# A change to a kernel

A Trainium2 kernel in raw Bass. Each change is traced through the code before it is run; then its result is given, and at the end why.

## The inputs

From the reference program:

~~~python
D_MODEL = 1024
BATCH = 1
SEQ = 256
DEPTH = 2
HEAD_DIM = 64
ROPE_DIM = HEAD_DIM // 4
ROPE_THETA = 500000.0
NORM_EPS = 1e-6
Q_BLOCK = 128
D_FF = 4 * D_MODEL
A_HEADS = 8
A_NOPE = HEAD_DIM - ROPE_DIM
A_KV_RANK = 256
IDX_HEADS = 8
IDX_DIM = 64
TOPK_MAX = 256
B_HEADS = 8
C_HEADS = 16
C_KV_GROUPS = 2
C_HPG = C_HEADS // C_KV_GROUPS
CMP_LEN = 32
CMP_STRIDE = 16
CMP_HIDDEN = 2 * HEAD_DIM
SEL_LEN = 64
SEL_N_MAX = 16
WINDOW = 512
N_BRANCH = 3
FORCE_SCORE = 1e4
AB_WIDTHS = (A_HEADS * HEAD_DIM, A_KV_RANK, ROPE_DIM, IDX_HEADS * IDX_DIM, IDX_DIM, IDX_HEADS,
             B_HEADS * HEAD_DIM, B_HEADS * HEAD_DIM, B_HEADS * HEAD_DIM, B_HEADS)
AB_IN = sum(AB_WIDTHS)
C_WIDTHS = (C_HEADS * HEAD_DIM,) + (C_KV_GROUPS * HEAD_DIM,) * 6 + (C_HEADS * N_BRANCH,)
C_IN = sum(C_WIDTHS)
MIX_WIDTH_AB = (A_HEADS + B_HEADS) * HEAD_DIM
MIX_WIDTH_C = C_HEADS * HEAD_DIM
N_EVEN = (DEPTH + 1) // 2
N_ODD = DEPTH // 2
DEPTH_2 = 1
N_MIXERS = 2
EXPAND = 2
EPS = 1e-6
def setup_inputs(seed=0):
    out = dict(first_inputs(seed))
    for name, value in second_inputs(seed + 1).items():
        if name != "x":
            out[name + "_2"] = value
    return out
def setup_inputs(seed=0):
    import zlib
    import numpy as np
    out = dict(_drawn_inputs(seed))
    spreads = {}
    factors = {'a_kv_norm': 8.0,
     'a_kidx_norm': 3.246,
     'c_b_gate': 4.165,
     'c_pe_k': 21.963,
     'c_pe_v': 8.0,
     'l0_norm_g_2': 3.899,
     'l0_q_norm_g_2': 8.0,
     'l0_k_norm_g_2': 8.0,
     'l0_lam_q1_2': 8.0,
     'l0_lam_k1_2': 8.0,
     'l0_lam_q2_2': 32.544,
     'l0_lam_k2_2': 26.04,
     'l0_head_norm_g_2': 23.799}
    for name, (base, spread) in spreads.items():
        noise = np.random.default_rng([zlib.crc32(name.encode()), seed]).standard_normal(out[name].shape)
        drawn = base * np.exp(spread * noise) if base else spread * noise
        out[name] = __import__('jax').numpy.asarray(drawn.astype(out[name].dtype))
    for name, factor in factors.items():
        out[name] = (out[name] * factor).astype(out[name].dtype)
    return out
~~~

## The kernel

This version passes the check below. Parts that the changes do not touch are left out, as marked.

~~~python
from contextlib import ExitStack
import numpy as np
import concourse.bass as bass
from concourse import mybir
F32 = mybir.dt.float32
F32R = mybir.dt.float32r
ALU = mybir.AluOpType
ACT = mybir.ActivationFunctionType
AX = mybir.AxisListType
P = 128
SEQ = 256
T = SEQ // P
D = 1024
KD = D // P
DFF = 4096
HD = 64
ROPE = 16
HALF = ROPE // 2
SCALE = HD ** -0.5
# ... lines 20 to 29 left out
C_HEADS = 16
CG = 2
HPG = C_HEADS // CG
# ... lines 33 to 36 left out
N_CMP = (SEQ - CMP_LEN) // CMP_STRIDE + 1
NJ = CMP_LEN // 2
# ... lines 39 to 49 left out
GW = 512
# ... lines 51 to 61 left out
U_CQ = U_C + 4
U_CMP = U_CQ + 4
# ... lines 64 to 90 left out
C_BM = C_CM + T * N_CMP
C_SLOPE = C_BM + HPG
C_HALF = C_SLOPE + L_HEADS
# ... lines 94 to 104 stand in the diff
    c = np.zeros((P, C_ALL), np.float32)
    q = np.arange(P)
    c[:, C_ID:C_ID + P] = np.eye(P)
# ... lines 108 to 112 left out
    for t, k0, nk in ((0, 0, P), (1, P, SEQ)):
# ... lines 114 to 119 left out
        seen = ends[None, :] <= tok[:, None]
# ... lines 121 to 134 left out
        self.eng, self.sem, self.n = eng, sem, 0
# ... lines 136 to 143 left out
    i, before = step
    return at(before * per + n, i, per)
def program(nc, x, stream, consts_d, cols_d, rows_d, sel_d, out):
    with ExitStack() as ctx:
        def sb(name, shape, dt=F32):
            return ctx.enter_context(nc.sbuf_tensor(name, shape, dt))
        def sem(name):
            return ctx.enter_context(nc.semaphore(name))
# ... lines 152 to 156 left out
        xh, xl = xhl[:, :, 0, :], xhl[:, :, 1, :]
        Y = sb("Y", [P, T, AB_IN])
        QK = sb("QK", [P, 21, SEQ])
# ... lines 160 to 163 left out
        col = sb("col", [P, COL_ALL])
# ... lines 165 to 183 left out
        st = sb("st", [P, 160])
# ... lines 185 to 195 left out
        acc = [ctx.enter_context(nc.psum_tensor(f"acc{i}", [P, 512], F32)) for i in range(4)]
        pair = [ctx.enter_context(nc.psum_tensor(f"pair{i}", [P, 512], F32)) for i in range(2)]
        ptp = ctx.enter_context(nc.psum_tensor("ptp", [P, 512], F32))
        misc = ctx.enter_context(nc.psum_tensor("misc", [P, 512], F32))
# ... lines 200 to 202 left out
        w_hi, w_lo, w_used = sem("w_hi"), sem("w_lo"), sem("w_used")
# ... lines 204 to 210 left out
        z_turned, z_act, z_dve = sem("z_turned"), sem("z_act"), sem("z_dve")
# ... lines 212 to 214 left out
        roped = sem("roped")
        a_stat, a_rstd = sem("a_stat"), sem("a_rstd")
# ... lines 217 to 223 stand in the diff
        s_scored, s_peaked, s_exped = sem("s_scored"), sem("s_peaked"), sem("s_exped")
        s_turned, s_copied, s_mixed = sem("s_turned"), sem("s_copied"), sem("s_mixed")
# ... lines 226 to 249 left out
        TK = ((0, 0, P), (1, P, SEQ))
# ... lines 251 to 268 left out
        def pe_group(pe, g, u0, n, w, k0=0, block_b=None, free=None, after=None, ready=None, close=True):
            for uu in range(n):
# ... lines 271 to 289 left out
                last.then_inc(w_used, 1)
                if after is not None:
                    after(uu)
        def pe_turn_block(pe, b, src, ccs=range(4)):
# ... lines 294 to 303 left out
        def pe_turn_z(pe, z, blocks, bank=None):
            bank = pair[z % 2] if bank is None else bank
            for c, tiles in enumerate(blocks):
                for t in range(T):
                    last = nc.tensor.transpose(bank[:, c * SEQ + t * P:c * SEQ + (t + 1) * P],
                                               tiles[t], ident)
            last.then_inc(z_turned, 1)
        def pe_scores(m, qi, ki, half, keys=None, moff=0):
            b = slice(64 * half, 64 * half + 64)
            for t, k0, nk in TK:
                last = nc.tensor.matmul(pair[m % 2][:, k0:k0 + nk], QK[b, qi, t * P:(t + 1) * P],
                                        QK[b, ki, 0:nk], start=True, stop=keys is None,
                                        skip_group_check=True)
# ... lines 317 to 333 left out
        def act_split(act, u, i=None):
            act.wait_ge(landed[u % RAW], at(16 * (u // RAW + 1), i, 16 * UPS // RAW))
            if u >= SPLIT:
                act.wait_ge(w_used, at(u - SPLIT + 1, i, UPS))
            nc.scalar.activation(wh[:, u % SPLIT, :], raw[:, u % RAW, :], ACT.Copy).then_inc(w_hi, 1)
        def dve_split(dve, u, i=None):
            dve.wait_ge(w_hi, at(u + 1, i, UPS))
            nc.vector.tensor_tensor(wl[:, u % SPLIT, :], raw[:, u % RAW, :],
                                    wh[:, u % SPLIT, :].bitcast(F32), ALU.subtract).then_inc(w_lo, 1)
        def act_turn_block(act, b, gain=None, ccs=range(4), k0=0):
            for cc in ccs:
# ... lines 345 to 347 left out
                src = pair[q % 2][:, :].rearrange("p (c s) -> p c s", c=2)
                if gain is None:
                    last = nc.scalar.activation(dst, src, ACT.Copy)
                else:
                    for c in range(2):
                        last = nc.scalar.activation(dst[:, c, :], src[:, c, :], ACT.Copy,
                                                    scale=col[:, gain + 2 * cc + c:gain + 2 * cc + c + 1])
                last.then_inc(hi_out, 1)
        def dve_turn_block(dve, b, gain=None, ccs=range(4), k0=0):
            for cc in ccs:
# ... lines 358 to 361 left out
                src = pair[q % 2][:, :].rearrange("p (c s) -> p c s", c=2)
# ... lines 363 to 380 left out
        def evac(eng, g, u_end, t, dst, scale, w, i=None, view=None):
            eng.wait_ge(w_used, at(u_end, i, UPS))
            src = acc[2 * (g % 2) + t][:, 0:w]
            if view is not None:
                src = view(src)
            if t == 0:
                nc.scalar.activation(dst, src, ACT.Copy, scale=scale[:, 0:1]).then_inc(ev_act, 1)
            else:
                nc.vector.tensor_scalar(dst, src, scale[:, 1:2], None, ALU.mult).then_inc(ev_dve, 1)
# ... lines 390 to 408 left out
        def head_pairs(c0, n=2):
# ... lines 410 to 415 left out
        AB_Z = ((pair[0], head_pairs(AQI)), (pair[1], head_pairs(AQI + 2 * P)),
                (ptp, [[kid[:, t, a, :] for t in range(T)] for a in range(2)]),
                (pair[0], head_pairs(AQ)), (pair[1], head_pairs(AQ + 2 * P)),
                (ptp, ka_pairs(0)), (misc, ka_pairs(2)),
                (pair[0], head_pairs(BQ)), (pair[1], head_pairs(BQ + 2 * P)),
                (ptp, head_pairs(BK)), (misc, head_pairs(BK + 2 * P)))
# ... lines 422 to 428 stand in the diff
        NZ_C = (len(c_blocks) + 1) // 2
        Z_L = Z_C + NZ_C
        def z_out(z, n, dst, scale=None, bank=None):
            bank = pair[z % 2] if bank is None else bank
            d, s = dst.rearrange("p c s -> p (c s)"), bank[:, 0:n * SEQ]
            if z % 2 == 0:
                ins = nc.scalar.activation(d, s, ACT.Copy, scale=1.0 if scale is None else scale)
            elif scale is None:
                ins = nc.vector.tensor_copy(d, s)
            else:
                ins = nc.vector.tensor_scalar(d, s, scale, None, ALU.mult)
            ins.then_inc((z_act, z_dve)[z % 2], 1)
        def z_free(eng, z):
            if z >= 2:
                eng.wait_ge((z_act, z_dve)[z % 2], z // 2)
# ... lines 444 to 457 left out
        kct = sml[:, 310:310 + CG * N_CMP]
        gx, gy = hr[0:CG * N_CMP, 0, :], hr[0:CG * N_CMP, 1, :]
        gk = sml[:, 450:480]
        gvr = hq[:, 0, 0:HPG * N_CMP]
# ... lines 462 to 485 left out
        def o_block(s, hd):
            return KD + 4 * (s % 2) + hd
        def o_bank(s, hd):
            return ptp[:, 0:SEQ] if s < FAST else (misc[:, SEQ:], pair[0][:, 0:SEQ], pair[1][:, 0:SEQ], pair[0][:, 0:SEQ])[hd]
        def o_turn_at(s):
            return (10, 12, 13, 15)
        block = ctx.enter_context(nc.Block())
# ... lines 493 to 500 stand in the diff
        def c_pt(st, a):
            return (pt, pt2)[st % 2][:, a, :]
# ... lines 503 to 509 left out
        def _(sp):
# ... lines 511 to 533 left out
        def _(pe):
            mm = nc.tensor.matmul
            def blocks(z0, blks, js, ready):
                for j in js:
                    ready(j)
                    z_free(pe, z0 + j)
                    pe_turn_z(pe, z0 + j, blks[2 * j:2 * j + 2])
# ... lines 541 to 543 left out
            def output_and_turn(g, u0, b, h0, behind):
                pe_group(pe, g, u0, 4, GW, block_b=b, after=behind)
                def turn(uu):
# ... lines 547 to 553 left out
            def mlp(f0, u0, b, h0, next_b, next_h0):
                def up(f, u, i=None, blocks_k=range(KD)):
# ... lines 556 to 569 left out
                    if blocks_k[-1] == KD - 1:
                        last.then_inc(w_used, 1)
# ... lines 572 to 581 left out
                def down(f, u, i=None):
                    down_ready(f, u, i)
                    down_part(f, u, 0)
                    down_part(f, u, 1).then_inc(w_used, 1)
# ... lines 586 to 589 left out
                for k in range(4):
                    mm(acc[k][:, :], zero[0:1, 0:P], zero[0:1, :], start=True, stop=False,
                       skip_group_check=True)
# ... lines 593 to 603 left out
                down_part(FT - 2, u, 1).then_inc(w_used, 1)
                down_part(FT - 1, u + 1, 1, (0,))
                turn_h(next_b, next_h0, 0)
                down_part(FT - 1, u + 1, 1, (1,)).then_inc(w_used, 1)
# ... lines 608 to 632 left out
            def forget_sums():
# ... lines 634 to 638 left out
                mm(misc[0:8, 384:512], lsg[:, 1, :], tri, start=False, stop=True,
                   skip_group_check=True).then_inc(pe_prep, 1)
# ... lines 641 to 650 left out
            def scores(st, q, keys, bias):
                if st >= 2:
                    pe.wait_ge(s_exped, 2 * (st - 1))
                banks = [c_bank(st, t).rearrange("p (a k) -> p a k", a=2) for t in range(T)]
                for t in range(T):
                    mm(banks[t], q[:, t * P:(t + 1) * P], keys[:, :, 0:(t + 1) * P],
                       start=True, stop=False, skip_group_check=True)
                for t in range(T):
                    bias(banks[t], t).then_inc(s_scored, 1)
            def causal(bank, t):
                return mm(bank[:, :, t * P:(t + 1) * P], idr[:, :], mskr[:, :, :], start=False, stop=True,
                          skip_group_check=True)
# ... lines 663 to 676 left out
            def ab_scores(st):
                if st < FOX:
                    def bias(bank, t):
                        n = (t + 1) * P
                        for a in range(2):
                            mm(bank[:, a, :], selr[:, 2 * st + a, :], decay[:, 0:n], start=False, stop=False,
                               skip_group_check=True)
                        return causal(bank, t)
                    scores(st, QK[:, B_QB + st, :], fox_keys(2 * st, 2), bias)
                else:
                    def bias(bank, t):
                        k0, n = TK[t][1:]
# ... lines 689 to 713 left out
            def between(u):
# ... lines 715 to 726 left out
                if u == U_KV + 1:
                    pe.wait_ge(z_act, 2)
                    pe.wait_ge(z_dve, 1)
# ... lines 730 to 747 left out
                if u == U_KB + 3:
                    pe.wait_ge(ev_act, left(G_KB))
                    pe.wait_ge(ev_dve, left(G_KB))
                    pe.wait_ge(z_act, 3)
                    pe.wait_ge(z_dve, 2)
# ... lines 753 to 761 left out
                if u == U_VB + 2:
# ... lines 763 to 765 left out
                    pe.wait_ge(z_act, 4)
                    pe.wait_ge(z_dve, 3)
# ... lines 768 to 783 left out
            def ab_output(uu):
# ... lines 785 to 787 left out
                if uu == 1:
                    pe.wait_ge(s_scaled, STEPS_AB)
# ... lines 790 to 792 left out
            def turn_compress(uu):
                if uu == 1:
                    pe.wait_ge(kv_doubled, 4)
                    for bank, v in ((ptp, kcd), (misc, vcd)):
                        for g in range(CG):
# ... lines 798 to 801 left out
                    last.then_inc(pe_prep, 1)
            pe_group(pe, G_C, U_C, 4, CQ, block_b=3, after=lambda uu: turn_rest(3, H_AB, uu))
# ... lines 804 to 810 stand in the diff
                u = U_CMP + k
                pe.wait_ge(w_lo, u + 1)
                for j in range(8):
                    ws = slice(j * P, (j + 1) * P)
                    c0 = (kv * NJ + uu * 8 + j) * CG * N_CMP
                    cs = slice(c0, c0 + CG * N_CMP)
                    last = mm3(misc[0:CG * N_CMP, kv * P:(kv + 1) * P], xw_h[:, cs], xw_l[:, cs],
                               wh[:, u % SPLIT, ws], wl[:, u % SPLIT, ws],
                               uu == 0 and j == 0, uu == 1 and j == 7)
                last.then_inc(w_used, 1)
                if k >= 2:
                    query_blocks(k - 2)
            def compressed(uu):
                n = CG * N_CMP
                if uu == 1:
                    pe.wait_ge(dve_prep, 8)
                    for kv in range(2):
                        last = nc.tensor.transpose(misc[:, 256 + kv * n:256 + (kv + 1) * n],
                                                   gy[:, kv * P:(kv + 1) * P], ident[0:n, 0:n])
                    last.then_inc(pe_prep, 1)
                if uu == 2:
# ... lines 832 to 845 stand in the diff
                if 0 <= it - 2 < STEPS_C:
# ... lines 847 to 854 stand in the diff
                if 0 <= it - 2 < STEPS_C:
                    turn_p(STEPS_AB + it - 2, 1)
                if 3 <= it < STEPS_C:
                    mix(STEPS_AB + it - 3, c_values(it - 3))
                if it == 3:
                    pe.wait_ge(q_roped, 6)
                    for j in (3, 4):
                        pe_turn_z(pe, Z_C + j, c_blocks[2 * j:2 * j + 2], acc[j - 1])
# ... lines 863 to 875 stand in the diff
                    pe.wait_ge(dve_prep, 11)
                    for k in range(4):
                        last = nc.tensor.transpose(acc[3][0:HPG * N_CMP, k * P:(k + 1) * P],
                                                   pc[:, k * HPG * N_CMP:(k + 1) * HPG * N_CMP], ident)
                    last.then_inc(pe_prep, 1)
                for at_it, t, half in ((10, 0, 1), (10, 1, 1), (12, 0, 0), (13, 1, 0)):
                    if it == at_it:
# ... lines 883 to 887 left out
                        mm(acc[2 + t][:, :], pct[:, k * P:(k + 1) * P], vcb[:, :],
                           start=True, stop=True, skip_group_check=True).then_inc(pe_prep, 1)
# ... lines 890 to 901 stand in the diff
            pe_group(pe, G_C + 3, U_CQ2, 4, GW, after=first_steps)
            for it in range(2, STEPS_C + 2):
                c_iter(it)
                if it == STEPS_C:
                    pe.wait_ge(dve_prep, 14)
                if it >= STEPS_C:
# ... lines 908 to 910 left out
            def c_output(uu):
# ... lines 912 to 915 left out
                if uu == 1:
                    pe.wait_ge(c_added, STEPS_C)
# ... lines 918 to 928 left out
            def l_scores(s, hd):
                if hd == 0:
                    pe.wait_ge(z_act, z_count(s, 2))
                    pe.wait_ge(z_dve, z_count(s, 3))
# ... lines 933 to 940 left out
            def l_mix(s, hd):
# ... lines 942 to 947 left out
                pe_pv(misc, pt[:, hd % 2, :], lambda c: Y[:, c, v0:v0 + VDIM], VDIM).then_inc(l_pv_done, 1)
# ... lines 949 to 960 left out
            def l_turn_heads(s, j0):
# ... lines 962 to 964 left out
                else:
                    pe.wait_ge(z_act, z_count(s, 0))
                    pe.wait_ge(z_dve, z_count(s, 1))
                for j in (j0, j0 + 1):
                    src = (j // 2) * GW + (j % 2) * 2 * P
# ... lines 970 to 1053 left out
        def _(act):
            s_ = nc.scalar
# ... lines 1056 to 1068 left out
            def exponentials(st):
# ... lines 1070 to 1073 left out
                for t in range(T):
                    act.wait_ge(s_peaked, 2 * st + t + 1)
                    for a in range(2):
                        n = (t + 1) * P
                        c0 = t * 2 * P + a * n
# ... lines 1079 to 1121 left out
            for cc in range(4):
# ... lines 1123 to 1126 left out
                for c in range(2):
                    k = 2 * cc + c
                    last = s_.activation(xh[:, k, :], opening[cc][:, c * SEQ:(c + 1) * SEQ], ACT.Copy,
                                         scale=col[:, G_ATTN0 + k:G_ATTN0 + k + 1])
# ... lines 1131 to 1139 left out
            def turned_out(z, dst, scale=1.0):
                act.wait_ge(z_turned, z + 1)
                s_.activation(dst.rearrange("p c s -> p (c s)"), AB_Z[z][0][:, :], ACT.Copy,
                              scale=scale).then_inc(z_act, 1)
            def even_keys(z, dst):
                act.wait_ge(z_turned, z + 1)
                s_.activation(dst, AB_Z[z][0][:, :].rearrange("p (c s) -> p c s", c=2), ACT.Copy,
                              scale=cst[:, C_HALF:C_HALF + 1]).then_inc(pad_act, 1)
            for u in range(U_ABO):
# ... lines 1149 to 1163 left out
                if u == U_QI + 1:
                    act.wait_ge(dve_prep, 1)
                    s_.activation(fe, fe, ACT.Exp, scale=-1.0).then_inc(act_c, 1)
                    act.wait_ge(act_c, 1)
                    s_.activation(fe, fe, ACT.Ln, bias=1.0).then_inc(act_prep, 1)
                if u == U_QI + 2:
                    act.wait_ge(c_turned, 1)
                    for c in range(2):
                        last = s_.activation(xh[:, KD + c, :], ptp[:, c * SEQ:(c + 1) * SEQ], ACT.Copy,
                                             scale=col[:, G_KVN + c:G_KVN + c + 1])
# ... lines 1174 to 1213 left out
            act.sem_inc(z_act, 2)
# ... lines 1215 to 1222 left out
            s_.activation(sml[:, 300:302], sml[:, 300:302], ACT.Exp).then_inc(lam_done, 1)
# ... lines 1224 to 1229 left out
            s_.activation(gate, gate, ACT.Tanh, scale=0.5).then_inc(act_prep, 1)
            split(U_CQ + 1 + LEAD)
            split(U_CQ + 2 + LEAD)
            act.wait_ge(dve_mid, 1)
# ... lines 1234 to 1243 stand in the diff
            for uu in range(1, 4):
                split(U_CK + uu + LEAD)
# ... lines 1246 to 1254 stand in the diff
                if 0 <= it - 2 < STEPS_C:
                    p_first(STEPS_AB + it - 2)
                if it - 1 < STEPS_C:
                    exponentials(STEPS_AB + it - 1)
                if it >= STEPS_C:
                    act_turn_block(act, 4, ccs=(it - STEPS_C,))
# ... lines 1261 to 1268 stand in the diff
                if it == 11:
# ... lines 1270 to 1275 stand in the diff
            act_sumsq(act, N_F, apart=True)
            for u in range(2):
# ... lines 1278 to 1299 left out
            def l_output_high(s, hd):
                act.wait_ge(l_o_turned, HPS * s + hd + 1)
                s_.activation(xh[:, o_block(s, hd), :], o_bank(s, hd), ACT.Copy, scale=gain_col).then_inc(l_o_hi, 1)
# ... lines 1303 to 1319 left out
            def project(s, u):
# ... lines 1321 to 1327 left out
                if u in (4, 8):
# ... lines 1329 to 1331 left out
                    s_.activation(spare(j), Y[:, :, j * GW:(j + 1) * GW], ACT.Square).then_inc(l_squared, 1)
                if u == (16 if s > 0 else 15):
                    act.wait_ge(ev_act, E0 + 4 * s + 4)
                    act.wait_ge(ev_dve, E0 + 4 * s + 4)
                    s_.activation(spare(2), Y[:, :, 3 * GW:4 * GW], ACT.Tanh, scale=0.5).then_inc(l_z_tanh, 1)
                for k, v in enumerate(z_turn_at(s)):
                    if u == v + 1:
                        j = 2 * k
                        act.wait_ge(z_turned, Z_L + 4 * s + j + 1)
# ... lines 1341 to 1363 left out
        def _(pool):
# ... lines 1365 to 1390 left out
            for t in range(T):
                g.tensor_copy(ka[:, t, :, 0:ROPE], Y[:, t, AKR:AKR + ROPE].unsqueeze(1)
                              .broadcast_to([P, 8, ROPE])).then_inc(roped, 1)
            pool.wait_ge(a_stat, 1)
            pc_.link(pool_rsqrt(rr(S_CKV), ss(S_CKV), KV_RANK, pc_.link))
            pool_rsqrt(rr(S_KI), ss(S_KI), HD, pc_.link).then_inc(a_rstd, 1)
# ... lines 1397 to 1403 left out
            def coefficients(st):
                pool.wait_ge(s_exped, 2 * st + 2)
                return g.tensor_tensor(c_stat(rs, st), c_stat(su, st),
                                       mone[:, 0:1].unsqueeze(2).broadcast_to([P, 2, T]), ALU.pow)
            for it in range(STEPS_AB):
# ... lines 1409 to 1416 stand in the diff
                    pool.wait_ge(ev_act, left(G_C + 1))
                    pool.wait_ge(ev_dve, left(G_C + 1))
                else:
                    pool.wait_ge(k_roped, 2)
                for t in range(T):
                    v = Y[:, t, c0:c0 + P].rearrange("p (g d) -> p g d", g=CG)
                    g.tensor_copy(dst[:, t].rearrange("p (g a) d -> p g a d", g=CG),
                                  v.unsqueeze(2).broadcast_to([P, CG, 2, HD])).then_inc(kv_doubled, 1)
            pool.wait_ge(dve_prep, 6)
            for it in range(STEPS_C + 3):
# ... lines 1427 to 1430 left out
                if it < STEPS_C:
                    s_ = STEPS_AB + it
# ... lines 1433 to 1436 left out
                if st >= 0:
                    pool.wait_ge(s_scaled, STEPS_AB + st + 1)
# ... lines 1439 to 1469 left out
            def table(s, hd):
# ... lines 1471 to 1474 left out
                g.tensor_tensor(tab(hd), dist, cst[:, c:c + 1].broadcast_to([P, KEYS]), ALU.mult).then_inc(l_table, 1)
# ... lines 1476 to 1503 left out
        def _(dve):
# ... lines 1505 to 1512 left out
            def residual_group(g, u0, n, half, i=None, ahead=True, scale=None):
# ... lines 1514 to 1516 left out
                dve.wait_ge(w_used, at(u0 + n, i, UPS))
                for t in range(T):
                    hs = h[:, t, half * 512:(half + 1) * 512]
                    if scale is None:
                        v_.tensor_tensor(hs, acc[2 * (g % 2) + t][:, :], hs, ALU.add).then_inc(h_done, 1)
# ... lines 1522 to 1524 left out
            def peaks(st):
                for t in range(T):
                    dve.wait_ge(s_scored, 2 * st + t + 1)
# ... lines 1528 to 1611 left out
            def idx_sums(y):
                dve.wait_ge(idx_relu, y + 1)
                for a in range(2):
# ... lines 1615 to 1617 left out
                    for t, k0, nk in TK:
                        c0 = t * 2 * P + a * nk
# ... lines 1620 to 1630 left out
            def turned_out(z, dst, scale=None):
# ... lines 1632 to 1635 left out
                else:
                    v_.tensor_scalar(d, AB_Z[z][0][:, :], scale, None, ALU.mult).then_inc(z_dve, 1)
            def odd_keys(z, dst):
                dve.wait_ge(z_turned, z + 1)
# ... lines 1640 to 1642 left out
            for u in range(U_ABO):
# ... lines 1644 to 1655 left out
                if u == U_QI + 2:
                    dve.wait_ge(act_prep, 1)
                    v_.scalar_tensor_tensor(out=lsg, in0=fl, scalar=0.0, in1=fe, op0=ALU.min,
                                            op1=ALU.subtract).then_inc(dve_prep, 1)
# ... lines 1660 to 1669 left out
                if u == U_QA + 1:
# ... lines 1671 to 1675 left out
                    v_.tensor_copy(kid[:, :, 1, HD:P], kid[:, :, 0, 0:HD]).then_inc(dve_prep, 1)
                if u == U_QA + 2:
                    dve.wait_ge(pe_prep, 1)
                    ch.link(v_.tensor_scalar(decay[0:B_HEADS, :], misc[0:B_HEADS, 256:512], -1.0, None, ALU.mult))
                    v_.scalar_tensor_tensor(out=decay[LOW:LOW + B_HEADS, :], in0=misc[0:B_HEADS, 256:512], scalar=-1.0,
                                            in1=decay[0:B_HEADS, :].bitcast(F32), op0=ALU.mult,
                                            op1=ALU.subtract).then_inc(decay_set, 1)
                    dve.wait_ge(decay_set, 1)
                    dve.sem_inc(dve_prep, 1)
                    v_.tensor_copy(idr[:, :], ident).then_inc(masks_set, 1)
                    v_.tensor_copy(mskr[:, :, :], caus[:, 0:P].unsqueeze(1).broadcast_to([P, 2, P])).then_inc(masks_set, 1)
# ... lines 1687 to 1734 left out
            dve.sem_inc(z_dve, 2)
# ... lines 1736 to 1742 left out
                dve_turn_block(dve, 3, G_ATTN1, (2 + uu,))
                split(U_C + uu + LEAD)
            dve.wait_ge(lam_done, 2)
# ... lines 1746 to 1751 stand in the diff
            dve.wait_ge(rstd_done, 3)
            evac(dve, G_C, U_C + 4, 1, Y[:, 1, 0:CQ], rr(N_A1), CQ)
# ... lines 1754 to 1764 left out
            for kv, bank in enumerate((ptp, misc)):
                for g in range(CG):
                    for a in range(2):
# ... lines 1768 to 1771 left out
                        c0 = kv * NJ * CG * N_CMP
# ... lines 1773 to 1780 left out
            v_.tensor_tensor(xw_l[:, :], xw[:, :], xw_h[:, :].bitcast(F32), ALU.subtract).then_inc(dve_prep, 1)
# ... lines 1782 to 1784 left out
            split(U_CMP + LEAD)
            dve.wait_ge(dve_prep, 7)
            dve.wait_ge(ev_act, left(G_C + 2))
            dve.wait_ge(ev_dve, left(G_C + 2))
# ... lines 1789 to 1796 stand in the diff
            ch.link(v_.tensor_scalar(gy, gy, 0.044715, 1.0, ALU.mult, ALU.add))
            v_.tensor_tensor(gy, gy, gx, ALU.mult).then_inc(dve_mid, 1)
# ... lines 1799 to 1805 left out
            v_.tensor_scalar(gk, misc[:, 256:256 + n], 0.5, None, ALU.mult)
            v_.tensor_scalar(gvr.rearrange("p (i c) -> p i c", c=n),
                             misc[:, 256 + n:256 + 2 * n].unsqueeze(1).broadcast_to([P, HPG // CG, n]), 0.5,
                             None, ALU.mult).then_inc(dve_prep, 1)
            split(U_CK + 2 + LEAD)
# ... lines 1811 to 1822 stand in the diff
            dve.wait_ge(ev_act, left(G_C + 3))
# ... lines 1824 to 1833 stand in the diff
            pct_t = [pc[:, t * NH * N_CMP:(t + 1) * NH * N_CMP].rearrange("p (h n) -> p h n", n=N_CMP)
                     for t in range(T)]
            pcall = pc[:, :].rearrange("p (h n) -> p h n", n=N_CMP)
            cm3 = cmx.rearrange("p (t h) -> p t h", t=T)
            over_keys = cmx.unsqueeze(2).broadcast_to([P, T * NH, N_CMP])
# ... lines 1839 to 1842 left out
            for it in range(STEPS_C + 2):
# ... lines 1844 to 1847 left out
                if 0 < it - 2 < STEPS_C:
                    p_second(STEPS_AB + it - 2)
                if it >= 3:
                    c_scaled(it - 3)
                if it >= STEPS_C:
                    dve_turn_block(dve, 4, ccs=(it - STEPS_C,))
# ... lines 1854 to 1861 stand in the diff
                                               .rearrange("p (h n) -> p h n", n=N_CMP),
                                               cst[:, C_CB + t * N_CMP:C_CB + (t + 1) * N_CMP].unsqueeze(1)
                                               .broadcast_to([P, NH, N_CMP]), ALU.add)
# ... lines 1865 to 1867 left out
                    v_.tensor_tensor(pcall, pcall, over_keys, ALU.subtract).then_inc(dve_mid, 1)
# ... lines 1869 to 1875 left out
                if it == 9:
                    dve.wait_ge(pe_prep, 6)
                    v_.tensor_copy(pct[:, :], acc[3][0:HPG * N_CMP, :]).then_inc(dve_prep, 1)
                if it in (12, 13):
                    t = it - 12
                    dve.wait_ge(pe_prep, 9 + t)
                    dve.wait_ge(c_added, 8)
# ... lines 1883 to 1888 stand in the diff
            for t in range(T):
                dve.wait_ge(sq_done, 5 + t)
# ... lines 1891 to 1945 left out
            def l_output_low(s, hd):
                dve.wait_ge(l_o_hi, HPS * s + hd + 1)
                k = o_block(s, hd)
                v_.scalar_tensor_tensor(out=xl[:, k, :], in0=o_bank(s, hd), scalar=gain_col,
                                        in1=xh[:, k, :].bitcast(F32), op0=ALU.mult, op1=ALU.subtract).then_inc(l_o_lo, 1)
# ... lines 1951 to 1979 left out
            def project(s, u):
# ... lines 1981 to 1992 left out
                for k, v in enumerate(z_turn_at(s)):
                    if u == v + 1:
                        j = 2 * k + 1
                        dve.wait_ge(z_turned, Z_L + 4 * s + j + 1)
# ... lines 1997 to 2001 left out
                if 0 < s < FAST and u in (17, 19):
                    if s == 1:
                        dve.wait_ge(h_done, H_F)
                    residual_group((u - 17) // 2, l_unit(s) + u - 1, 2, (u - 17) // 2, ahead=False,
                                   scale=rr(N_F) if s == 1 else None)
# ... lines 2007 to 2029 left out
            for half in range(2):
                if half == 0:
                    dve.wait_ge(l_half, HPS)
                else:
                    dve.wait_ge(w_used, UNITS)
                for t in range(T):
                    hs = h[:, t, half * 512:(half + 1) * 512]
                    v_.tensor_tensor(hs, acc[2 * half + t][:, :], hs, ALU.add).then_inc(h_done, 1)
# ... lines 2038 to 2075 left out
def kernel(**inputs):
# ... lines 2077 to 2082 left out
    assert stream.shape[0] == UNITS
    def chunks(v):
        return v.reshape(-1, P).T
# ... lines 2086 to 2092 stand in the diff
    rows = np.concatenate([a["ab_b_forget"][0], a["a_kidx_norm"][0], a["c_b_gate"][0].reshape(CG, HPG, 3).transpose(2, 1, 0).reshape(-1), a["l0_lam_q1_2"],
                           a["l0_lam_k1_2"], a["l0_lam_q2_2"], a["l0_lam_k2_2"], a["final_norm"]])
    rows = np.ascontiguousarray(np.broadcast_to(rows[None, :], (P, rows.shape[0])))
    arrays = {"x": np.ascontiguousarray(a["x"].reshape(T, P, D)), "stream": stream, "consts": constants(),
              "cols": cols, "rows": rows, "sel": selectors()}
# ... lines 2098 to 2103 left out
~~~

## The check

Each version is built for the chip and then run in the instruction-level simulator with its race detector on. The run must end, and the outputs must be finite and agree with the reference within bounds. A version can fail by a data race, a semaphore race, a deadlock, NaN or inf, wrong values, a read of memory that it has not written, or a refusal by the build. The simulator fills memory that was never written with NaN and refuses most reads of bytes that still belong to an earlier tile.

## Change 1, to the kernel above

~~~diff
--- before.py
+++ after.py
@@ -94,11 +94,11 @@
 C_ALL = C_HALF + 2
 LOW = 32
 G_ATTN0, G_MLP0, G_ATTN1, G_MLP1, G_L0, G_KVN = 0, 8, 16, 24, 32, 40
-PE_K, PE_V, W2K, W2V = 42, 58, 74, 138
-GQ, GK = 202, 203
-G_FIN = 204
-G_HN = 212
-COL_ALL = 213
+PE_K, PE_V, W2K, W2V = 42, 58, 74, 202
+GQ, GK = 266, 267
+G_FIN = 268
+G_HN = 276
+COL_ALL = 277
 R_W = (8, 64, 48, 64, 64, 64, 64, 1024)
 (R_BF, R_KI, R_BG, R_Q1, R_K1, R_Q2, R_K2, R_FIN, R_ALL) = np.cumsum((0,) + R_W).tolist()
 def constants():
@@ -217,7 +217,7 @@
         c_turned, c_hi, c_lo = sem("c_turned"), sem("c_hi"), sem("c_lo")
         dve_prep, act_prep, pe_prep = sem("dve_prep"), sem("act_prep"), sem("pe_prep")
         kv_doubled = sem("kv_doubled")
-        pad_zeroed, k_padded = sem("pad_zeroed"), sem("k_padded")
+        q_hi, q_lo = sem("q_hi"), sem("q_lo")
         sel_set, decay_set, picked_set = sem("sel_set"), sem("decay_set"), sem("picked_set")
         pad_act, pad_dve = sem("pad_act"), sem("pad_dve")
         masks_set, k_roped, o_seeded = sem("masks_set"), sem("k_roped"), sem("o_seeded")
@@ -422,7 +422,6 @@
         NZ_AB = len(AB_Z)
         kcd = ka[:, :, 0:4, :]
         vcd = ka[:, :, 4:8, :]
-        B_Q, B_PAD = 0, 8
         c_blocks = ([tiles_of(Y, CQ + P * i) for i in range(4)] + [tiles_of(Y, CKS), tiles_of(Y, CKW)]
                     + [tiles_of(Y, CQ + P * i) for i in range(4, HPG)])
         Z_C = NZ_AB
@@ -493,8 +492,18 @@
         STEPS_AB = A_HEADS // 2 + B_HEADS // 2
         FOX = B_HEADS // 2
         STEPS_C = C_HEADS
-        def c_keys(g):
-            return QK[:, B_PAD + 2 * g:B_PAD + 2 * g + 2, :]
+        def c_q(st, n=1):
+            tile, at_ = ((xh, KD + 4), (xl, KD + 4), (xh, 0), (xh, 4))[st // 4]
+            return tile[:, at_ + st % 4:at_ + st % 4 + n, :]
+        def c_keys(g, part):
+            return (xh, xl)[part][:, KD + 2 * g:KD + 2 * g + 2, :]
+        def own(g):
+            return slice(64 * g, 64 * g + 64), slice(64 - 64 * g, 128 - 64 * g)
+        def c_q_half(z, g, rows):
+            return c_q(4 * z, 4)[rows, g::2, :]
+        def c_q_bank(z):
+            return (pair[Z_C % 2], pair[(Z_C + 1) % 2], acc[2], acc[3])[z]
+        KC_AT, VC_AT = 320, 352
         FLOOR = -1e20
         def c_bank(st, t):
             return (pair, acc)[t][st % 2][:, 0:2 * (t + 1) * P]
@@ -804,7 +813,7 @@
             pe_group(pe, G_C + 1, U_CQ, 4, GW, after=turn_compress)
             def query_blocks(j):
                 pe.wait_ge(q_roped, 4)
-                blocks(Z_C, c_blocks, (j,), lambda j: None)
+                pe_turn_z(pe, Z_C + j, c_blocks[2 * j:2 * j + 2], c_q_bank(j))
             pe.wait_ge(dve_prep, 7)
             for k in range(4):
                 kv, uu = divmod(k, 2)
@@ -832,14 +841,23 @@
                     pe.wait_ge(dve_prep, 9)
                     for g in range(CG):
                         gs = slice(g * N_CMP, (g + 1) * N_CMP)
-                        mm(misc[64 * g:64 * g + 64, 320:320 + N_CMP], col[:, W2K:W2K + HD], gk[:, gs],
+                        k0 = KC_AT + N_CMP * g
+                        mm(misc[:, k0:k0 + N_CMP], col[:, W2K:W2K + 2 * HD], gk[:, gs],
                            start=True, stop=True, skip_group_check=True)
-                    mm(misc[0:HPG * N_CMP, 336:336 + HD], gvr, col[:, W2V:W2V + HD],
+                    mm(misc[0:HPG * N_CMP, VC_AT:VC_AT + HD], gvr, col[:, W2V:W2V + HD],
                        start=True, stop=True, skip_group_check=True).then_inc(pe_prep, 1)
             pe_group(pe, G_C + 2, U_CK, 4, GW, after=compressed)
             def c_scores(n):
-                i, g = divmod(n, CG)
-                scores(STEPS_AB + n, QK[:, B_Q + i, :], c_keys(g), causal)
+                st = STEPS_AB + n
+                if st >= 2:
+                    pe.wait_ge(s_exped, 2 * (st - 1))
+                banks = [c_bank(st, t).rearrange("p (a k) -> p a k", a=2) for t in range(T)]
+                for t in range(T):
+                    for part in range(2):
+                        mm(banks[t], c_q(n)[:, 0, t * P:(t + 1) * P], c_keys(n % CG, part)[:, :, 0:(t + 1) * P],
+                           start=part == 0, stop=False, skip_group_check=True)
+                for t in range(T):
+                    causal(banks[t], t).then_inc(s_scored, 1)
             def c_values(n):
                 return lambda a: lambda s: Y[:, s, (CVS, CVW)[a] + HD * (n % CG):(CVS, CVW)[a] + HD * (n % CG + 1)]
             def c_iter(it):
@@ -847,8 +865,7 @@
                     turn_p(STEPS_AB + it - 2, 0)
                 if it < STEPS_C:
                     if it == 8:
-                        pe.wait_ge(z_act, 8)
-                        pe.wait_ge(z_dve, 8)
+                        pe.wait_ge(q_lo, 12)
                     c_scores(it)
                 if it >= STEPS_C:
                     mix(STEPS_AB + it - 3, c_values(it - 3))
@@ -863,13 +880,13 @@
                 if it in (5, 6):
                     t = it - 5
                     if t == 0:
-                        pe.wait_ge(z_act, 8)
-                        pe.wait_ge(z_dve, 8)
+                        pe.wait_ge(q_lo, 12)
                         pe.wait_ge(dve_prep, 10)
-                    for i in range(HPG):
-                        c0 = (t * HPG + i) * CG * N_CMP
-                        last = mm(acc[2][:, c0:c0 + CG * N_CMP], QK[:, B_Q + i, t * P:(t + 1) * P],
-                                  kct[:, :], start=True, stop=True, skip_group_check=True)
+                    for n in range(STEPS_C):
+                        c0 = (t * STEPS_C + n) * N_CMP
+                        k0 = (n % CG) * N_CMP
+                        last = mm(acc[2][:, c0:c0 + N_CMP], c_q(n)[:, 0, t * P:(t + 1) * P].bitcast(F32),
+                                  kct[:, k0:k0 + N_CMP], start=True, stop=True, skip_group_check=True)
                     if t == 1:
                         last.then_inc(pe_prep, 1)
                 if it == 9:
@@ -890,12 +907,12 @@
             def first_steps(uu):
                 if uu == 0:
                     pe.wait_ge(k_roped, 4)
-                    blocks(Z_C, c_blocks, (2,), lambda j: None)
+                    pe.wait_ge(q_lo, 2)
+                    pe_turn_z(pe, Z_C + 2, c_blocks[4:6], c_q_bank(0))
                 if uu == 2:
                     pe.wait_ge(masks_set, 2)
-                    pe.wait_ge(z_act, 7)
-                    pe.wait_ge(z_dve, 7)
-                    pe.wait_ge(k_padded, 1)
+                    pe.wait_ge(q_hi, 8)
+                    pe.wait_ge(q_lo, 8)
                     c_iter(0)
                 if uu == 3:
                     c_iter(1)
@@ -1234,10 +1251,17 @@
             s_.activation(xw_h[:, :], xw[:, :], ACT.Copy).then_inc(act_prep, 1)
             split(U_CQ + 3 + LEAD)
             evac(act, G_C + 1, U_CQ + 4, 0, Y[:, 0, CQ:CQ + GW], rr(N_A1), GW)
+            def q_high(z, turn):
+                act.wait_ge(z_turned, turn + 1)
+                for g in range(CG):
+                    rows, _ = own(g)
+                    src = c_q_bank(z)[rows, :].rearrange("p (c s) -> p c s", c=2)
+                    s_.activation(c_q_half(z, g, rows), src, ACT.Copy, scale=SCALE).then_inc(q_hi, 1)
             for uu in range(4):
                 split(U_CMP + uu + LEAD)
-            act.wait_ge(z_turned, Z_C + 2)
-            z_out(Z_C + 1, 2, QK[:, 2:4, :], SCALE)
+                if uu == 2:
+                    q_high(0, Z_C)
+            q_high(1, Z_C + 1)
             split(U_CK + LEAD)
             act.wait_ge(dve_mid, 2)
             s_.activation(gy, gy, ACT.Tanh, scale=0.7978845608028654).then_inc(act_prep, 1)
@@ -1246,9 +1270,11 @@
             evac(act, G_C + 2, U_CK + 4, 0, Y[:, 0, CKS:CKS + GW], rr(N_A1), GW)
             split(U_CQ2 + LEAD)
             act.wait_ge(z_turned, Z_C + 3)
-            act.wait_ge(pad_zeroed, 1)
-            s_.activation(c_keys(0)[0:64, :, :].rearrange("p c s -> p (c s)"), pair[Z_C % 2][0:64, :],
-                          ACT.Copy).then_inc(k_padded, 1)
+            act.wait_ge(w_used, U_CMP + 4)
+            for g in range(CG):
+                src = c_q_bank(0)[own(g)[0], :].rearrange("p (c s) -> p c s", c=2)
+                for rows in own(g):
+                    s_.activation(c_keys(g, 0)[rows, :, :], src, ACT.Copy).then_inc(q_hi, 1)
             for uu in range(1, 4):
                 split(U_CQ2 + uu + LEAD)
             for it in range(1, STEPS_C + 2):
@@ -1261,8 +1287,8 @@
                 if it == 1:
                     evac(act, G_C + 3, U_CQ2 + 4, 0, Y[:, 0, CQ + GW:CQ + 2 * GW], rr(N_A1), GW)
                 if it == 4:
-                    act.wait_ge(z_turned, Z_C + 4)
-                    z_out(Z_C + 3, 2, QK[:, 4:6, :], SCALE, acc[2])
+                    q_high(2, Z_C + 3)
+                    q_high(3, Z_C + 4)
                 if it == 8:
                     act.wait_ge(dve_mid, 3)
                     s_.activation(pc[:, :], pc[:, :], ACT.Exp).then_inc(act_prep, 1)
@@ -1270,6 +1296,7 @@
                     for t in range(T):
                         act.wait_ge(pe_prep, 7 + t)
                         s_.activation(o_tok[:, t, 512:1024], acc[2 + t][:, :], ACT.Copy).then_inc(o_seeded, 1)
+            act.sem_inc(z_act, 2)
             output_and_turn(U_CO, 5, G_MLP1)
             mlp(FT, U_M1, N_M1, 6, G_L0)
             act.wait_ge(h_done, H_M1)
@@ -1409,8 +1436,6 @@
                 coefficients(it).then_inc(s_coef, 1)
             mlp_rstd(N_M0, 2)
             residual_rstd(N_A1, 3)
-            g.memset(QK[:, B_PAD:B_PAD + 4, :], 0.0).then_inc(pad_zeroed, 1)
-            g.memset(kct, 0.0)
             g.memset(o_tok[:, :, 0:512], 0.0).then_inc(pool_const, 1)
             for c0, dst in ((CVC, vcd), (CKC, kcd)):
                 if c0 == CVC:
@@ -1746,6 +1771,15 @@
             ch.link(v_.tensor_tensor(sml[:, 302:303], sml[:, 301:302], sml[:, 300:301], ALU.subtract))
             ch.link(v_.tensor_scalar(neg_lam, sml[:, 302:303], -LAM_0, None, ALU.add))
             ch.link(v_.tensor_scalar(gain_col, gain_col, 0.5 * (1.0 - LAM_0) * VDIM ** 0.5, None, ALU.mult))
+            def q_low(z, turn, seen):
+                dve.wait_ge(z_turned, turn + 1)
+                for g in range(CG):
+                    rows, other = own(g)
+                    dve.wait_ge(q_hi, seen + g + 1)
+                    src = c_q_bank(z)[rows, :].rearrange("p (c s) -> p c s", c=2)
+                    v_.scalar_tensor_tensor(out=c_q_half(z, g, other), in0=src, scalar=SCALE,
+                                            in1=c_q_half(z, g, rows).bitcast(F32), op0=ALU.mult,
+                                            op1=ALU.subtract).then_inc(q_lo, 1)
             tmp = vaf[:, 512:1024]
             for uu in range(2, 4):
                 split(U_C + uu + LEAD)
@@ -1789,8 +1823,7 @@
             rope(v_, ch, heads_of(Y[:, :, CQ:CQ + GW], 8), 8, tmp, q_roped)
             for uu in range(1, 4):
                 split(U_CMP + uu + LEAD)
-            dve.wait_ge(z_turned, Z_C + 1)
-            z_out(Z_C, 2, QK[:, 0:2, :], SCALE)
+            q_low(0, Z_C, 0)
             dve.wait_ge(w_used, U_CMP + 4)
             ch.link(v_.tensor_copy(gx, misc[0:CG * N_CMP, 0:2 * P]))
             ch.link(v_.tensor_tensor(gy, gx, gx, ALU.mult))
@@ -1811,12 +1844,10 @@
             split(U_CK + 3 + LEAD)
             dve.wait_ge(pool_const, 2)
             dve.wait_ge(pe_prep, 4)
-            for g in range(CG):
-                gb = slice(64 * g, 64 * g + 64)
-                v_.tensor_copy(kct[gb, g * N_CMP:(g + 1) * N_CMP], misc[gb, 320:320 + N_CMP])
+            v_.tensor_copy(kct, misc[:, KC_AT:KC_AT + CG * N_CMP])
             n = HPG * N_CMP
             v_.tensor_tensor(vcb.rearrange("p (i d) -> p i d", i=HPG),
-                             misc[0:n, 336:336 + HD].unsqueeze(1).broadcast_to([n, HPG, HD]),
+                             misc[0:n, VC_AT:VC_AT + HD].unsqueeze(1).broadcast_to([n, HPG, HD]),
                              cst[0:n, C_BM:C_BM + HPG].unsqueeze(2).broadcast_to([n, HPG, HD]),
                              ALU.mult).then_inc(dve_prep, 1)
             evac(dve, G_C + 2, U_CK + 4, 1, Y[:, 1, CKS:CKS + GW], rr(N_A1), GW)
@@ -1824,10 +1855,15 @@
             dve.wait_ge(ev_dve, left(G_C + 3))
             rope(v_, ch, heads_of(Y[:, :, CKS:CKS + 2 * P], 4), 4, tmp, k_roped)
             split(U_CQ2 + LEAD)
+            q_low(1, Z_C + 1, 2)
             dve.wait_ge(z_turned, Z_C + 3)
-            dve.wait_ge(pad_zeroed, 1)
-            v_.tensor_copy(c_keys(1)[64:128, :, :].rearrange("p c s -> p (c s)"),
-                           pair[Z_C % 2][64:128, :]).then_inc(z_dve, 1)
+            for g in range(CG):
+                natural = own(g)[0]
+                dve.wait_ge(q_hi, 4 + 2 * g + 2)
+                src = c_q_bank(0)[natural, :].rearrange("p (c s) -> p c s", c=2)
+                for rows in own(g):
+                    v_.tensor_tensor(c_keys(g, 1)[rows, :, :], src, c_keys(g, 0)[natural, :, :].bitcast(F32),
+                                     ALU.subtract).then_inc(q_lo, 1)
             for uu in range(1, 4):
                 split(U_CQ2 + uu + LEAD)
             NH = C_HEADS
@@ -1854,8 +1890,8 @@
                 if it == 1:
                     evac(dve, G_C + 3, U_CQ2 + 4, 1, Y[:, 1, CQ + GW:CQ + 2 * GW], rr(N_A1), GW)
                 if it == 4:
-                    dve.wait_ge(z_turned, Z_C + 5)
-                    z_out(Z_C + 4, 2, QK[:, 6:8, :], SCALE, acc[3])
+                    q_low(2, Z_C + 3, 8)
+                    q_low(3, Z_C + 4, 10)
                 if it == 7:
                     dve.wait_ge(pe_prep, 5)
                     ch.link(*[v_.tensor_tensor(pct_t[t], acc[2][:, t * NH * N_CMP:(t + 1) * NH * N_CMP]
@@ -1883,6 +1919,7 @@
                     v_.tensor_tensor(o_tok[:, t, 0:512], acc[2 + t][:, :], o_tok[:, t, 0:512],
                                      ALU.add).then_inc(dve_prep, 1)
             dve.wait_ge(dve_prep, 14)
+            dve.sem_inc(z_dve, 3)
             output_and_turn(G_CO, U_CO, 5, G_MLP1, lambda: c_scaled(STEPS_C - 1))
             mlp(FT, U_M1, 6, G_L0)
             dve.wait_ge(fin_squared, 1)
@@ -2086,7 +2123,7 @@
     cols = [chunks(a["attn_norm"][0]), chunks(a["mlp_norm"][0]), chunks(a["attn_norm"][1]),
             chunks(a["mlp_norm"][1]), chunks(a["l0_norm_g_2"]), chunks(a["a_kv_norm"][0]),
             chunks(a["c_pe_k"][0].reshape(-1)), chunks(a["c_pe_v"][0].reshape(-1)),
-            a["c_cmp_k_w2"][0], a["c_cmp_v_w2"][0],
+            a["c_cmp_k_w2"][0], a["c_cmp_k_w2"][0], a["c_cmp_v_w2"][0],
             np.tile(a["l0_q_norm_g_2"], 2)[:, None], np.tile(a["l0_k_norm_g_2"], 2)[:, None],
             chunks(a["final_norm"]), a["l0_head_norm_g_2"][:, None]]
     cols = np.ascontiguousarray(np.concatenate(cols, axis=1))
~~~

### Trace

1. Hunks in order.
- Column constants: W2K widens to 128 columns, W2V moves to 202, COL_ALL becomes 277.
- Semaphores: `pad_zeroed, k_padded` go, `q_hi, q_lo` come.
- `B_Q, B_PAD` go.
- `c_q`, `c_keys(g, part)`, `own`, `c_q_half`, `c_q_bank`, `KC_AT`, `VC_AT` come; C queries and keys move from QK into xh/xl.
- PE: `query_blocks` drops z_free; the misc columns of kc and vc move; `c_scores` does two matmuls per t; waits become q_lo 12; the compressed scores run over 16 heads; first_steps waits q_lo 2, then q_hi 8 and q_lo 8.
- ACT: `q_high` at four places, key copies, `sem_inc(z_act, 2)`.
- Pool: two memsets go.
- DVE: `q_low` at four places, the full kct copy, key residuals, `sem_inc(z_dve, 3)`.
- Host: `c_cmp_k_w2` appears twice in cols.

2. Column offsets. The order is 42 (+16) 58 (+16) 74 (+128) 202 (+64) 266, 267, 268 (+8) 276, total 277. The host list has w2k, w2k, w2v, then two single columns, final_norm as 8 and one last column. The offsets agree.

3. Which head is where? NZ_AB counts 11 entries, so Z_C = 11. Turn j=0 places blocks 0,1, j=1 blocks 2,3, j=2 the keys, j=3 blocks 4,5, j=4 blocks 6,7. `c_q_half(z, g, rows)` picks slots g and g+2 of the four at 4z. Source block 2z goes to head 4z+g and block 2z+1 to head 4z+2+g, which is n = 2i+g. For z=3, g=1 the heads are 13 and 15, in xh 5 and 7. `o_block` already reaches KD+7 = 15, so KD+4..KD+7 exists in both xh and xl.

4. Arithmetic. For g=0, rows 0-63 of a query block hold round(SCALE*q) and rows 64-127 hold SCALE*q minus it. `c_keys(g, 0)` holds the high key in both halves, `c_keys(g, 1)` the low key in both. The 128-row contraction sums (qh+ql)·kh, then (qh+ql)·kl. The first matmul per bank has start, the second accumulates, and causal closes. t=1 streams 2*256 = 512 columns, one bank. The old zero padding has no role left, because each head has its own block.

5. Compressed keys. `col[:, W2K:W2K + 2 * HD]` gives kc in both row halves, at misc 320..334 and 335..349. vc is at 352..415, while the transposes ended at 316. The starts clear only has_written bits, not data, as the Trainium skill's PSUM page says, and each result is a single matmul. `kct` is copied whole, 30 columns, so the removed memset leaves no unwritten byte. The scores land at (t*16+n)*15, equal to the old (t*8+i)*30+15g; the last ends at 480. The product is (qh+ql)·kc, and SCALE is in q as before. Both operands are F32 after bitcast.

6. Semaphore counts. ACT q_hi: q_high(0) 1,2; q_high(1) 3,4; keys g=0 5,6 and g=1 7,8; q_high(2) 9,10; q_high(3) 11,12. DVE waits 1,2, then 3,4, then 6,8, then 9,10, then 11,12. q_lo reaches 2, 4, 8, 10, 12. PE's waits on 2, 8 and 12 fit, and each semaphore has one incrementing engine.

7. Is pair[1] free when `query_blocks(0)` writes it without z_free? Its last earlier users are the turns of block 3, read by ACT and DVE. G_C with block_b=3 consumes all eight produced blocks, so its waits should cover those reads; the wait lines inside pe_group are left out. PE reaches CMP after G_C. For turn Z_C+2 into pair[1], `pe.wait_ge(q_lo, 2)` covers DVE, and DVE waited q_hi 2, so it covers ACT. Scores of step 8 write pair[0]; q_lo 8 follows q_low(1), which read it. Step 9 writes pair[1] after both key readers.

8. Bank collisions. q_low g=0 may read rows 0-63 of a bank while ACT reads rows 64-127. Those are quadrants 0,1 against 2,3, and the PSUM page says different quadrants of one bank run clean. The keys behave the same: DVE g=0 waits 6, after both ACT copies from rows 0-63. The same holds in acc[2] and acc[3]. PE overwrites acc[2] at it=5 only after q_lo 12.

9. Operand legality. q_low has one PSUM input and one SBUF input, both starting on the same partition, with its output in the other half starting at 0 or 64. The key residuals are likewise. No instruction has two SBUF tensor inputs in different quadrants. ACT's cross-half copies take 64 rows from 0 to 64 or back. The F32R destinations are written by ACT and DVE, as l_output_high and l_output_low write them.

10. Are the xh blocks free? xh 0..7 feed G_C+3. q_high(2) at it=4 follows the evac at it=1, which waited w_used U_CQ2+4. KD..KD+3 is written after `act.wait_ge(w_used, U_CMP + 4)`; the placement of xw_h and xw_l is left out, but their 1920 floats would fit in four 512-float block pairs, which would explain that wait. DVE's low keys come behind q_hi. KD+4.. is written from the middle of CMP; if xw itself lay there, its last reader is before dve_prep 7, which PE awaits before the turn. At it=16 turn block 4 writes xh 0,1, behind PE turns issued after c_scores(15), and matmuls complete in order.

11. Deadlock in CMP? ACT does splits uu=0,1,2, then waits for the turn PE makes after unit k=2. PE needs w_lo U_CMP+3, whose split is index U_CMP+2, already issued if LEAD is not negative. It also needs q_roped 4, which DVE gives before its loop. DVE stops in its loop for w_hi of U_CMP+3+LEAD, which ACT issues after q_high(0). PE k=3 needs index U_CMP+3, already split when LEAD is at least 1 (its value is left out). No cycle appears.

12. Deadlock in CQ2? PE uu=0 waits k_roped 4 and q_lo 2, both earlier on DVE than q_low(1). DVE then waits z_turned Z_C+3 and q_hi 8; ACT needs only the turn and old w_used. At it=4 ACT and DVE wait for turns 14 and 15, which PE issues at it=3. PE waits q_lo 12 at it=5. Open and acyclic.

13. z counts for the last layer. The old C part gave z_act Z_C+1 and Z_C+3 (2), and z_dve Z_C, the keys and Z_C+4 (3). The added sem_incs give 2 and 3, so both stand at 8 as before. PE's waits on 8 in C are gone, and later increments follow z_turned.

14. Pool. The remaining memset still carries `pool_const`, so DVE's wait for 2 is met. No printed line still uses the removed names.

15. Weighing. No fault was found in indices, counts, banks or order. The riskiest new access is the write of queries and keys into xh/xl blocks KD..KD+7, closed by `act.wait_ge(w_used, U_CMP + 4)` and the z_turned waits, with some residue from unseen aliases. The forecast is a pass.

Verdict before the run: it passes the check (chance of passing: 77 in 100).

### Result

The version passed the check.

## Why change 1 passed

A near version failed with a data race:

~~~text
PsumBankConflict: PSUM bank conflict (core 0): DVE READ(pair1) and the earlier Activation READ(pair1) both use PSUM bank 5, partitions 0-31, and nothing orders them: the earlier instruction is Activation instruction #304 and engine DVE is only synchronized with Activation instructions through #303.
Prior Instruction I-5064 : ACT Activation out=[dt.float32r@xhl_set+528384:[[8192, 64], [512, 2], [1, 256]]] in=[dt.float32@pair1_set:[[512, 64], [1, 512]], 0, 1, 0] func=ActivationFunctionType.Copy  update:S[q_hi]++1
[cut]
~~~

From that version to this one:

~~~diff
--- before.py
+++ after.py
@@ -1860,5 +1860,5 @@
             for g in range(CG):
                 natural = own(g)[0]
-                dve.wait_ge(q_hi, 4 + 2 * g + 1)
+                dve.wait_ge(q_hi, 4 + 2 * g + 2)
                 src = c_q_bank(0)[natural, :].rearrange("p (c s) -> p c s", c=2)
                 for rows in own(g):
~~~

The tightest place is the reuse of `pair[1]` for the key turn. ACT reads each key half twice, once for every `rows in own(g)`, so `q_hi` reaches 5 and 6 for g=0 and 7 and 8 for g=1. DVE then reads the same partitions for the residuals.

`dve.wait_ge(q_hi, 4 + 2 * g + 2)` gives 6 and 8, after both ACT reads of that half.

The near version waited for 5 and 7. The value 5 covers the copy that writes `c_keys(0, 0)` in rows 0-63, the SBUF operand DVE needs, but not the second copy, which still reads PSUM partitions 0-63. The message names that copy: `xhl_set+528384` is 64·8192 + 4096, partition 64 at block KD, and its input is pair1 from partition 0. DVE was ordered only through #303, and nothing ordered it after #304.

The rule comes from the message and the PSUM page of the Trainium skill: two engines may not use one bank and 32-partition quadrant at once, reads included. ACT's later g=1 copies read partitions 64-127, other quadrants, so 6 is enough for g=0.

The trace in hindsight. The forecast was right. Step 8 decided it: "DVE g=0 waits 6, after both ACT copies from rows 0-63", the exact ordering whose loss fails the near version; step 6 has the counts.

Step 9 is false in "The key residuals are likewise", said after "its output in the other half": `for rows in own(g)` writes both halves. Their input starts do agree.

Steps 7, 10, 11 and 13 rested on left-out lines: the waits in pe_group, where `xw_h` and `xw_l` lie and which blocks turn block 4 writes, LEAD, and the earlier z counts. Step 10's block-pair fit and its "xh 0,1" were guesses. The pass settles these doubts for the simulator only; a chip run is not run.

To carry over. When one engine copies the same PSUM rows several times and another engine then reads them, count the wait to the last of those reads, not to the copy that produces the needed operand, because read against read in one bank and quadrant also conflicts.
